# A change to a kernel

A Trainium2 kernel in raw Bass. Each change is traced through the code before it is run; then its result is given, and at the end why.

## The inputs

From the reference program:

~~~python
D_MODEL = 2048
BATCH = 1
SEQ = 1024
DEPTH = 1
CHUNK = 64
N_MEM = 256
EPS = 1e-6
A_HEADS = 16
A_KV_HEADS = 2
A_HEAD_DIM = 64
WINDOW = 128
WINDOW_CHUNKS = WINDOW // CHUNK
A_WIDTH = A_HEADS * A_HEAD_DIM
B_HEADS = 4
B_HEAD_DIM = 128
B_WIDTH = B_HEADS * B_HEAD_DIM
IDX_HEADS = 4
IDX_DIM = 64
TOPK_MAX = 256
Q_BLOCK = 128
C_HEADS = 4
C_HEAD_DIM = 128
C_WIDTH = C_HEADS * C_HEAD_DIM
MIX_WIDTH = A_WIDTH + B_WIDTH + C_WIDTH
N_BUCKETS = 32
MAX_DISTANCE = 1024
N_BIAS_HEADS = A_HEADS + B_HEADS
SPLIT_SIZES = (A_WIDTH, A_KV_HEADS * A_HEAD_DIM, A_KV_HEADS * A_HEAD_DIM,
               B_WIDTH, B_WIDTH, B_WIDTH,
               IDX_HEADS * IDX_DIM, IDX_DIM, IDX_HEADS,
               C_WIDTH, MIX_WIDTH)
IN_WIDTH = sum(SPLIT_SIZES)
kernel_name = "hybrid_chunk_causal_swa_dsa_memory_block"
_drawn_inputs = setup_inputs
def setup_inputs(seed: int = 0) -> dict:
    key = jax.random.key(seed)
    ks = jax.random.split(key, 10)
    f32 = jnp.float32
    x = jax.random.normal(ks[0], (BATCH, SEQ, D_MODEL), f32)
    mem = jax.random.normal(ks[1], (BATCH, N_MEM, D_MODEL), f32)
    g_norm = 1.0 + 0.01 * jax.random.normal(ks[2], (DEPTH, D_MODEL), f32)
    w_in = jax.random.normal(ks[3], (DEPTH, D_MODEL, IN_WIDTH), f32) * D_MODEL ** -0.5
    sinks = jax.random.normal(ks[4], (DEPTH, A_HEADS), f32)
    rel_bias = 0.5 * jax.random.normal(ks[5], (N_BUCKETS, N_BIAS_HEADS), f32)
    g_mem = 1.0 + 0.01 * jax.random.normal(ks[6], (DEPTH, D_MODEL), f32)
    w_mem_kv = jax.random.normal(ks[7], (DEPTH, D_MODEL, 2 * C_WIDTH), f32) * D_MODEL ** -0.5
    w_out = jax.random.normal(ks[8], (DEPTH, MIX_WIDTH, D_MODEL), f32) * MIX_WIDTH ** -0.5
    g_final = 1.0 + 0.01 * jax.random.normal(ks[9], (D_MODEL,), f32)
    return {"x": x, "mem": mem, "g_norm": g_norm, "w_in": w_in, "sinks": sinks,
            "rel_bias": rel_bias, "g_mem": g_mem, "w_mem_kv": w_mem_kv,
            "w_out": w_out, "g_final": g_final}
def setup_inputs(seed=0):
    import zlib
    import numpy as np
    out = dict(_drawn_inputs(seed))
    spreads = {}
    factors = {'g_norm': 8.0, 'sinks': 8.0, 'g_mem': 8.0, 'g_final': 5.571}
    for name, (base, spread) in spreads.items():
        noise = np.random.default_rng([zlib.crc32(name.encode()), seed]).standard_normal(out[name].shape)
        drawn = base * np.exp(spread * noise) if base else spread * noise
        out[name] = __import__('jax').numpy.asarray(drawn.astype(out[name].dtype))
    for name, factor in factors.items():
        out[name] = (out[name] * factor).astype(out[name].dtype)
    return out
~~~

## The kernel

This version passes the check below. Parts that the changes do not touch are left out, as marked.

~~~python
import math
from contextlib import ExitStack
import concourse.bass as bass
from concourse import mybir
F32 = mybir.dt.float32
F32R = mybir.dt.float32r
BF16 = mybir.dt.bfloat16
ALU = mybir.AluOpType
ACT = mybir.ActivationFunctionType
AX = mybir.AxisListType
P = 128
SEQ, D = 1024, 2048
KT = D // P
NB = SEQ // P
NMEM = 256
EPS = 1e-6
CHUNK = 64
TOPK = 256
ROUNDS = TOPK // 8
NBUCKET, MAXDIST = 32, 1024
AH, BH, CH = 16, 4, 4
A_SCALE = 64 ** -0.5
BC_SCALE = 128 ** -0.5
MASKED = -3.0e38
TAKEN = -3.3e38
BELOW_MASKED = -3.2e38
C_AQ, C_AK, C_AV = 0, 1024, 1152
C_BQ, C_BK, C_BV = 1280, 1792, 2304
C_IQ, C_IK = 2816, 3072
C_CQ, C_GATE = 3140, 3652
IKW = 68
MEM_TILES = 8
T_AK, T_AV, T_IQ, T_IK, T_Q0 = 8, 9, 10, 12, 13
T_LOOP = 14
T_B = T_LOOP + 24
T_BHEAD = T_B + 2
T_ALL = T_BHEAD + 13
N_OUT = 4 * T_ALL
B_POS = [0, 3, 6, 10, 14, 18, 22, 26]
B_LAST = [0, 2, 4, 6, 9, 12, 15, 18]
def bucket_edges():
    half, exact = NBUCKET // 2, NBUCKET // 4
    def bucket(rel):
        n = abs(rel)
        if n < exact:
            b = n
        else:
            b = min(half - 1, exact + int(math.log(n / exact) / math.log(MAXDIST / exact) * (half - exact)))
        return b + (half if rel > 0 else 0)
    out, first = [], -(SEQ - 1)
# ... lines 51 to 55 left out
def mix_tile(m):
    return m + 12 if m < 4 else m - 4
class Semaphores:
    def __init__(self, sem):
# ... lines 60 to 68 left out
        self.ta_done = sem("ta_done")
        self.ident_zero = sem("ident_zero")
        self.ident_ready = sem("ident_ready")
        self.zeroed = sem("zeroed")
# ... lines 73 to 84 left out
        self.w_low = sem("w_low")
        self.w_used = sem("w_used")
        self.pg_free = sem("pg_free")
        self.pq_free = sem("pq_free")
        self.stage_ready = sem("stage_ready")
        self.v_turned = sem("v_turned")
        self.kz_copied = sem("kz_copied")
        self.kz_moved = sem("kz_moved")
        self.kz1_copied = sem("kz1_copied")
        self.kz1_moved = sem("kz1_moved")
        self.ikz_copied = sem("ikz_copied")
        self.ikz_moved = sem("ikz_moved")
        self.iwT_ready = sem("iwT_ready")
# ... lines 98 to 113 left out
        self.biasA_loaded = sem("biasA_loaded")
        self.sink_ready = sem("sink_ready")
        self.memkv_ready = sem("memkv_ready")
        self.logits_ready = sem("logits_ready")
        self.S_biased = sem("S_biased")
        self.S_max = sem("S_max")
# ... lines 120 to 126 left out
        self.ot_copied = sem("ot_copied")
        self.yf_ready = sem("yf_ready")
        self.y_high = sem("y_high")
        self.y_low = sem("y_low")
        self.y_free = sem("y_free")
# ... lines 132 to 146 left out
def hybrid_layer(nc, x, mem, g_norm, w_in, sinks, rel_bias, g_mem, w_mem_kv, w_out, g_final, out):
    ctx = ExitStack()
    with ctx:
        def dram(name, shape, dt=F32):
            return nc.dram_tensor(name, shape, dt, kind="Internal").ap()
        VA_LEN, VB_LEN = 384, 1152
        va_dram = dram("va_dram", (AH, VA_LEN))
        vb_dram = dram("vb_dram", (BH, VB_LEN))
        ta_dram = dram("ta_dram", (AH, P, 256))
# ... lines 156 to 162 left out
        def at(name, shape, dt, offset):
            return nc.alloc_sbuf_tensor_at(name, shape, dt, offset=offset)
        def take(nbytes):
            end[0] += nbytes
            return end[0] - nbytes
        KB = 1024
# ... lines 169 to 182 left out
        SA = at("SA", [P, 3, 2, 257], F32, R3)
        SB = at("SB", [P, 2, SEQ], F32, R3)
        acc = at("acc", [P, 2, SEQ], F32, R3)
        av_stage = at("av_stage", [P, SEQ], F32, R3)
        PT = at("PT", [P, SEQ], F32, R3 + 8 * KB)
        relu_s = at("relu_s", [P, 2, SEQ], F32, R3 + 8 * KB)
        W = at("W", [P, SEQ], F32, R3 + 12 * KB)
        iwT = at("iwT", [P, SEQ], F32, R3 + 12 * KB)
        bv_stage = at("bv_stage", [P, SEQ], F32, R3 + 12 * KB)
        oT = at("oT", [P, SEQ], F32, R3 + 16 * KB)
        yf = at("yf", [P, SEQ], F32, R3 + 20 * KB)
        iq = at("iq", [P, 2, SEQ], F32, R3 + 16 * KB)
        yhi_s = at("yhi_s", [P, SEQ], F32R, R3 + 24 * KB)
# ... lines 196 to 200 left out
        q0 = at("q0", [P, SEQ], F32, R4)
        kz = at("kz", [P, 2, SEQ], F32, R4 + 4 * KB)
# ... lines 203 to 205 left out
        ak = at("ak", [P, SEQ], F32, R4 + 12 * KB)
        biasB = at("biasB", [P, SEQ], F32, R4 + 12 * KB)
        x_res = at("x_res", [P, 4, 512], F32, R4)
        R5 = take(16 * KB)
        VA = at("VA", [AH, VA_LEN], F32, R5)
        VB = at("VB", [BH, VB_LEN], F32, R5 + 2 * KB)
        mk = at("mk", [P, CH, NMEM], F32, R5)
        bk0 = at("bk0", [P, SEQ], F32, R5)
        mv = at("mv", [P, 2, CH, P], F32, R5 + 4 * KB)
        bv0 = at("bv0", [P, NB, P], F32, R5 + 4 * KB)
        gx_b = at("gx_b", [P, D], F32, R5 + 8 * KB)
        av = at("av", [P, NB, P], F32, R5 + 8 * KB)
        bv1 = at("bv1", [P, NB, P], F32, R5 + 8 * KB)
        sg = at("sg", [P, SEQ], F32, R5 + 12 * KB)
        gf_b = at("gf_b", [P, D], F32, R5)
        R6 = take(6 * KB)
        biasA = at("biasA", [P, 2, 256], F32, R6)
        maskB = at("maskB", [P, 2, SEQ], BF16, R6)
        mask_s = at("mask_s", [P, SEQ], BF16, R6 + 4 * KB)
        mv_stage = at("mv_stage", [P, NMEM], F32, R6)
        mk_now = at("mk_now", [P, NMEM], F32, R6)
        mv_now = at("mv_now", [P, 2, P], F32, R6 + KB)
        sq_junk = at("sq_junk", [P, D], BF16, R6)
# ... lines 229 to 248 left out
        def pb(name):
            return ctx.enter_context(nc.psum_tensor(name, [P, 2, 512], F32))
        PG, PQ, L, TO = pb("PG"), pb("PQ"), pb("L"), pb("TO")
        PROJ = (PG, PQ)
        T, O = TO[:, 0, :], TO[:, 1, :]
        bank = [t[:, i, :] for t in (PG, PQ, L, TO) for i in range(2)]
        def wide(t):
            return t[:, :, :].rearrange("p a b -> p (a b)")
        s = Semaphores(lambda n: ctx.enter_context(nc.semaphore(n)))
        w_loaded = [ctx.enter_context(nc.semaphore(f"w_loaded{i}")) for i in range(4)]
        x_loaded = [ctx.enter_context(nc.semaphore(f"x_loaded{i}")) for i in range(2)]
        xres_loaded = [ctx.enter_context(nc.semaphore(f"xres_loaded{i}")) for i in range(4)]
        y_loaded = [ctx.enter_context(nc.semaphore(f"y_loaded{i}")) for i in range(15)]
# ... lines 262 to 270 left out
        def _(sp):
            def chunk(n, c, src, k=4, width=P, first=False):
                if not first:
                    sp.wait_ge(s.w_low, n - 3)
                dst = w_raw[:, c, 0:512].rearrange("p (k n) -> p k n", k=k)[:, :, 0:width]
                sp.dma_start(dst, src).then_inc(w_loaded[c], 16)
            def tile(t, view, col, width=P, first=False):
                for c in range(4):
                    chunk(4 * t + c, c, view[c, :, :, bass.ds(col, width)], width=width, first=first)
# ... lines 280 to 294 left out
            skew = bass.AP(va_dram.tensor, va_dram.offset + P - 1, [[VA_LEN, AH], [-1, P], [1, 256]])
            sp.dma_start(ta_dram, skew).then_inc(s.ta_built, 16)
            sp.wait_ge(s.vb_stored, 16)
            skew = bass.AP(vb_dram.tensor, vb_dram.offset + P - 1, [[VB_LEN, BH], [-1, P], [1, SEQ]])
# ... lines 299 to 306 left out
            ta_w = ta_dram.rearrange("h p k -> p h k")
            sp.dma_start(ta_w[0:CHUNK, :, 192:256], neg_src).then_inc(s.ta_done, 16)
            sp.dma_start(ta_w[CHUNK:P, :, 0:CHUNK], neg_src).then_inc(s.ta_done, 16)
            with sp.Fori(1, MEM_TILES) as t:
                tile(t, w_mem_v, t * P)
# ... lines 312 to 316 left out
            tile(T_Q0, w_in_v, C_CQ)
            with sp.Fori(0, 3) as i:
                tile(T_LOOP + 2 * i, w_in_v, C_GATE + 12 * P + i * P)
                tile(T_LOOP + 1 + 2 * i, w_in_v, C_CQ + P + i * P)
            tile(T_LOOP + 6, w_in_v, C_GATE + 15 * P)
            tile(T_LOOP + 7, w_in_v, C_AQ)
            with sp.Fori(0, 7) as i:
                tile(T_LOOP + 8 + 2 * i, w_in_v, C_GATE + i * P)
                tile(T_LOOP + 9 + 2 * i, w_in_v, C_AQ + P + i * P)
            tile(T_LOOP + 22, w_in_v, C_GATE + 7 * P)
            tile(T_LOOP + 23, w_in_v, C_BQ)
            tile(T_B, w_in_v, C_BK)
            tile(T_B + 1, w_in_v, C_BV)
            with sp.Fori(0, 3) as h:
                tile(T_BHEAD + 4 * h, w_in_v, C_GATE + 8 * P + h * P)
                tile(T_BHEAD + 4 * h + 1, w_in_v, C_BQ + P + h * P)
                tile(T_BHEAD + 4 * h + 2, w_in_v, C_BK + P + h * P)
                tile(T_BHEAD + 4 * h + 3, w_in_v, C_BV + P + h * P)
            tile(T_BHEAD + 12, w_in_v, C_GATE + 11 * P)
            def load_y(half, m):
                cols = slice(512 * half, 512 * half + 512)
                sp.dma_start(y_hi[:, m, cols].bitcast(F32), yhi_dram[m, :, cols].bitcast(F32)).then_inc(y_loaded[m], 16)
                sp.dma_start(y_lo[:, m, cols].bitcast(F32), ylo_dram[m, :, cols].bitcast(F32)).then_inc(y_loaded[m], 16)
            def load_residual(q, col, half):
                for j in range(4):
                    if not (isinstance(q, int) and q == 0):
                        sp.wait_ge(s.out_free, 8 + 4 * (q - 1) + j + 1)
                    sp.dma_start(x_res[:, j, :], x_v[4 * half + j, :, bass.ds(col, 512)]).then_inc(xres_loaded[j], 16)
            def out_chunk(q, m, col):
                chunk(N_OUT + 16 * q + m, m % 4, w_out_v[mix_tile(m), :, bass.ds(col, 512)], k=1, width=512)
            for m in range(16):
                out_chunk(0, m, 0)
                if m == 0:
                    sp.wait_ge(s.y_free, 32 * 16)
                if m < 15:
                    if m % 4 == 0:
                        sp.wait_ge(s.w_used, 4 * T_ALL - 4 + m // 4 + 1)
                    load_y(0, m)
            sp.wait_ge(s.logits_ready, 8 * 16)
            sp.wait_ge(s.sg_ready, 1)
            load_residual(0, 0, 0)
            def out_loads(q, col, half, y_from=15):
                for m in range(16):
                    if m == 8:
                        load_residual(q, col, half)
                    out_chunk(q, m, col)
                    if m % 2 == 0 and y_from + m // 2 < 15:
                        load_y(1, y_from + m // 2)
# ... lines 365 to 372 left out
        def _(pool):
            pool.memset(ident[:, :], 0.0).then_inc(s.ident_zero, 1)
            pool.wait_ge(s.ident_zero, 1)
            pool.affine_select(out=ident[:, :], in_=ident[:, :], compare_op=ALU.not_equal, fill=1.0, base=0,
                               pattern=[[-1, P]], channel_multiplier=1).then_inc(s.ident_ready, 1)
            def low(n, c):
                pool.wait_ge(s.w_high, n + 1)
                pool.tensor_tensor(w_lo[:, c, :], w_raw[:, c, :], w_hi[:, c, :].bitcast(F32), ALU.subtract)\
                    .then_inc(s.w_low, 1)
# ... lines 382 to 386 left out
            def normalise(g, b, kind):
                pool.wait_ge(s.recip_ready, g + 1)
                if kind == "A":
                    k0 = P if b == 0 else 0
                    for e in range(2):
                        v = SA[:, b % 3, e, k0:256]
                        last = pool.tensor_tensor(v, v, rec[:, b, e:e + 1].to_broadcast([P, 256 - k0]), ALU.mult)
                else:
                    w = NMEM if kind == "C" else P * (b + 1)
                    v = SA[:, b % 3, 0, 0:w] if kind == "C" else SB[:, b % 2, 0:w]
                    last = pool.tensor_tensor(v, v, rec[:, b, 0:1].to_broadcast([P, w]), ALU.mult)
                last.then_inc(s.norm_ready, 1)
            def gated(m, pg_count):
                pool.wait_ge(s.ot_copied, 8 * m + 8)
                pool.wait_ge(s.pg_free, pg_count)
                pool.tensor_tensor(yf[:, :], oT[:, :], sg[:, :], ALU.mult).then_inc(s.yf_ready, 1)
            def y_low(m):
                pool.wait_ge(s.y_high, m + 1)
                pool.tensor_tensor(ylo_s[:, :], yf[:, :], yhi_s[:, :].bitcast(F32), ALU.subtract)\
                    .then_inc(s.y_low, 1)
            def mix(m, kind):
                for slot in range(16):
                    if slot % 2 == 0:
                        low(4 * T_LOOP + 8 * m + slot // 2 + 3, (slot // 2 + 3) % 4)
                    if 1 <= slot <= 8:
                        normalise(8 * m + slot - 1, slot - 1, kind)
                    if slot == 13:
                        gated(m, m + 8)
                    if slot == 15:
                        y_low(m)
# ... lines 417 to 420 left out
            for n in range(4 * T_B, 4 * T_BHEAD):
                low(n + 3, (n + 3) % 4)
            def head(h, pos, last=False):
                m = 12 + h
                for slot in range(24 if last else 32):
# ... lines 426 to 439 left out
            def y_last(half):
                cols = slice(512 * half, 512 * half + 512)
                pool.wait_ge(s.ot_copied, 8 * 15 + 4 + 4 * half)
                pool.wait_ge(s.sg_ready, 1)
                pool.tensor_tensor(yf[:, cols], oT[:, cols], sg[:, cols], ALU.mult).then_inc(s.yf_ready, 1)
                pool.wait_ge(s.y_high, 16 + half)
                pool.tensor_tensor(y_lo[:, 15, cols], yf[:, cols], y_hi[:, 15, cols].bitcast(F32), ALU.subtract)\
                    .then_inc(s.y_low, 1)
# ... lines 448 to 456 left out
        def store_scores(act, b):
            act.wait_ge(s.isc_done, b - 1)
            w = isc_width[b - 2]
            act.dma_start(isc_dram[b - 2, :, 0:w], acc[:, b % 2, 0:w]).then_inc(isc_stored[b % 2], 16)
        @block.scalar
        def _(act):
            def norm_root(j, e, raw):
                act.activation(sq_junk[:, :], raw, ACT.Square, accum_out=ssq[:, e:e + 1]).then_inc(s.sq_done, 1)
                act.wait_ge(s.ms_done, j + 1)
                act.activation(rms[:, e:e + 1], ms[:, e:e + 1], ACT.Sqrt).then_inc(s.rt_done, 1)
            def norm_high(j, e, dst, col):
                for kg in range(4):
                    act.wait_ge(s.turned, 4 * j + kg + 1)
                    act.activation(dst[:, 4 * kg:4 * kg + 4, bass.ds(col, P)],
                                   bank[4 * e + kg].rearrange("p (k t) -> p k t", k=4), ACT.Copy).then_inc(s.tr_hi, 1)
# ... lines 472 to 490 left out
            def high(t, c, first=False):
                act.wait_ge(w_loaded[c], 16 * t + 16)
                if not first:
                    act.wait_ge(s.w_used, 4 * t + c - 3)
                act.activation(w_hi[:, c, :], w_raw[:, c, :], ACT.Copy).then_inc(s.w_high, 1)
            def highs_ahead(t, c):
                if c == 0:
                    high(t, 3)
                else:
                    high(t + 1, c - 1)
            for c in range(3):
                high(0, c, first=True)
            def tile_highs(t):
                for c in range(4):
                    if isinstance(t, int) and t == 0 and c == 0:
                        high(0, 3, first=True)
                    else:
                        highs_ahead(t, c)
# ... lines 509 to 524 left out
            def values(t, stage, dst, count):
                p = PROJ[t % 2]
                act.wait_ge(s.w_used, 4 * t + 4)
                act.activation(stage[:, :], wide(p), ACT.Copy).then_inc(s.stage_ready, 1)
                act.wait_ge(s.v_turned, count)
                act.activation(dst[:, :, :].rearrange("p k d -> p (k d)"), wide(p), ACT.Copy)\
                   .then_inc(proj_free[t % 2], 1)
# ... lines 532 to 548 left out
            act.wait_ge(s.ikz_copied, 1)
            act.dma_start(ikz[CHUNK:P, 1, :], ikz[0:CHUNK, 0, :]).then_inc(s.ikz_moved, 16)
            act.wait_ge(s.iw_turned, 1)
            for slot in range(8):
# ... lines 553 to 565 left out
            act.wait_ge(s.w_used, 4 * T_Q0 + 4)
            act.activation(q0[:, :], wide(PQ), ACT.Copy).then_inc(s.pq_free, 1)
            act.wait_ge(s.isc_st0, 48)
            act.wait_ge(s.isc_st1, 48)
            def gate_exp(m, t):
                act.wait_ge(s.w_used, 4 * t + 4)
                act.activation(sg[:, :], wide(PG), ACT.Exp, scale=-1.0).then_inc(s.gate_exp, 1)
            def probs(g, b, kind):
                act.wait_ge(s.neg_ready, g + 1)
# ... lines 575 to 588 left out
            def turned_probs(g, b, kind):
                act.wait_ge(s.pt_ready, g + 1)
                a, z = (0, 256) if kind == "C" else (256 if b == 0 else 0, 512)
                act.activation(PT[:, a:z], T[:, a:z], ACT.Copy).then_inc(s.pt_copied, 1)
            def head_out(g, b):
                act.wait_ge(s.ot_ready, g + 1)
                act.activation(oT[:, P * b:P * b + P], O[:, 0:P], ACT.Copy).then_inc(s.ot_copied, 1)
            def y_high(m):
                act.wait_ge(s.yf_ready, m + 1)
                act.wait_ge(s.y_free, 32 * m + 32)
                act.activation(yhi_s[:, :], yf[:, :], ACT.Copy).then_inc(s.y_high, 1)
            def y_row(dst, m):
                return dst[bass.ds(m, 1), :, :].rearrange("o p t -> (o p) t").bitcast(F32)
            def y_store(m):
                act.wait_ge(s.y_low, m + 1)
                act.dma_start(y_row(yhi_dram, m), yhi_s[:, :].bitcast(F32)).then_inc(s.y_free, 16)
                act.dma_start(y_row(ylo_dram, m), ylo_s[:, :].bitcast(F32)).then_inc(s.y_free, 16)
            def mix(m, kind, pair=None, width=0):
                for slot in range(17):
                    if slot == 0 and kind == "A":
                        act.wait_ge(s.ta_done, 32)
                        act.wait_ge(s.S_max, 8 * m)
                        act.dma_start(biasA[:, :, :], ta_dram[bass.ds(2 * (m - 4), 2), :, :]
                                      .rearrange("h p k -> p h k")).then_inc(s.biasA_loaded, 16)
                    if slot == 0 and kind == "C":
                        act.activation(mk_now[:, :], mk[:, bass.ds(m, 1), :].rearrange("p o n -> p (o n)"), ACT.Copy)
                        act.activation(mv_now[:, :, :], mv[:, :, bass.ds(m, 1), :].rearrange("p k o d -> p k (o d)"),
                                       ACT.Copy).then_inc(s.memkv_ready, 1)
                    if 4 <= slot <= 11:
                        turned_probs(8 * m + slot - 4, slot - 4, kind)
                    if 5 <= slot <= 12:
                        head_out(8 * m + slot - 5, slot - 5)
                    if 1 <= slot <= 8:
                        probs(8 * m + slot - 1, slot - 1, kind)
                    if slot == 1 and pair is not None:
                        act.wait_ge(s.mask_done, pair + 1)
                        act.dma_start(mask_dram[pair, :, 0:width], mask_s[:, 0:width]).then_inc(s.mask_stored, 16)
                        act.dma_start(W[:, 0:width], isc_dram[pair, :, 0:width]).then_inc(s.W_loaded, 16)
                    if slot % 2 == 0 and slot < 16:
                        c = slot // 2
                        highs_ahead(T_LOOP + 2 * m + c // 4, c % 4)
                    if slot == 8:
                        gate_exp(m, T_LOOP + 2 * m)
                act.wait_ge(s.w_used, 4 * (T_LOOP + 2 * m + 2))
                act.activation(q0[:, :], wide(PQ), ACT.Copy).then_inc(s.pq_free, 1)
                y_high(m)
                y_store(m)
            for kind, lo, width in (("C", 0, 512), ("A", 2, 768), ("A", 4, 1024)):
                if lo == 4:
                    act.activation(kz[CHUNK:P, 1, :], ak[CHUNK:P, :], ACT.Copy).then_inc(s.kz1_copied, 1)
                    act.dma_start(kz[0:CHUNK, 0, :], ak[CHUNK:P, :]).then_inc(s.kz_moved, 16)
                if lo == 0:
                    act.wait_ge(s.kz_moved, 16)
                with act.Fori(lo, lo + 2) as pair:
                    mix(2 * pair, kind, pair, width)
                    mix(2 * pair + 1, kind)
            act.wait_ge(s.mask_done, 7)
            act.dma_start(mask_dram[6, :, :], mask_s[:, :]).then_inc(s.mask_stored, 16)
            tile_highs(T_B)
            act.wait_ge(s.w_used, 4 * T_B + 4)
            act.activation(bk0[:, :], wide(PG), ACT.Copy).then_inc(s.pg_free, 1)
            tile_highs(T_B + 1)
            def stage_values(t):
                act.wait_ge(s.w_used, 4 * t + 4)
                act.activation(bv_stage[:, :], wide(PQ), ACT.Copy).then_inc(s.stage_ready, 1)
            stage_values(T_B + 1)
            act.wait_ge(s.mask_stored, 16 * 7)
            def head(h, pos):
                m = 12 + h
                last = h == BH - 1
                def load_mask(b):
                    src = mask_dram[max(0, b - 1), :, P:3 * P] if b == 1 else mask_dram[max(0, b - 1), :, 0:P * (b + 1)]
                    act.dma_start(maskB[:, b % 2, 0:P * (b + 1)], src).then_inc((s.mask_ld0, s.mask_ld1)[b % 2], 16)
                act.wait_ge(s.S_max, 8 * m)
                if h == 0:
                    act.wait_ge(s.tb_built, 16)
                act.dma_start(biasB[:, :], tb_dram[h]).then_inc(s.biasB_loaded, 16)
                load_mask(0)
                load_mask(1)
                for slot in range(25 if last else 33):
                    if slot == 2:
                        act.wait_ge(s.v_turned, 6 + h)
                        act.activation((bv0, bv1)[h % 2][:, :, :].rearrange("p k d -> p (k d)"), wide(PQ), ACT.Copy)\
                           .then_inc(s.pq_free, 1)
                    for b in range(NB):
                        two = b >= 4
                        if slot == pos[b] + 4:
                            act.wait_ge(s.bpt_ready, 12 * h + (2 * b - 4 if two else b) + 1)
                            n = P * min(4, b + 1)
                            act.activation(PT[:, 0:n], T[:, 0:n], ACT.Copy).then_inc(s.bpt_copied, 1)
                        if slot == pos[b] + 5 and two:
                            act.wait_ge(s.bpt_ready, 12 * h + 2 * b - 4 + 2)
                            n = P * (b - 3)
                            act.activation(PT[:, 512:512 + n], T[:, 0:n], ACT.Copy).then_inc(s.bpt_copied, 1)
                        if slot == pos[b] + 6:
                            head_out(8 * m + b, b)
# ... lines 685 to 688 left out
                    if last and slot == 8:
                        gate_exp(m, T_BHEAD + 4 * h)
                        act.activation(gate_last[:, :], wide(PG), ACT.Copy).then_inc(s.pg_free, 1)
                    if slot % 2 == 0 and slot < (8 if last else 32):
                        c = slot // 2
# ... lines 694 to 701 left out
                    if slot == 16 and not last:
                        act.wait_ge(s.w_used, 4 * (T_BHEAD + 4 * h + 2))
                        act.activation((q0, q1)[(h + 1) % 2][:, :], wide(PQ), ACT.Copy).then_inc(s.pq_free, 1)
                    if slot == 24 and not last:
                        act.wait_ge(s.w_used, 4 * (T_BHEAD + 4 * h + 3))
                        act.activation((bk0, bk1)[(h + 1) % 2][:, :], wide(PG), ACT.Copy).then_inc(s.pg_free, 1)
                if last:
                    y_last(1)
                else:
                    stage_values(T_BHEAD + 4 * h + 3)
                    y_high(m)
                    y_store(m)
            def y_last(half):
                act.wait_ge(s.yf_ready, 16 + half)
                cols = slice(512 * half, 512 * half + 512)
                act.activation(y_hi[:, 15, cols], yf[:, cols], ACT.Copy).then_inc(s.y_high, 1)
            for h in range(BH - 1):
                head(h, B_POS)
            head(BH - 1, B_LAST)
            def roots(half):
                act.wait_ge(s.fin_ms, half + 1)
                act.activation(rms[:, 0:4], ms[:, 0:4], ACT.Sqrt).then_inc(s.fin_rt, 1)
            def store_out(half):
                for j in range(4):
                    act.wait_ge(s.fin_done, 4 * half + j + 1)
                    act.dma_start(out_v[4 * half + j], h_res[:, j, :]).then_inc(s.out_stored, 16)
            def squares(q, n):
                for j in range(4):
                    act.wait_ge(s.out_free, 8 + 4 * q + j + 1)
                    act.activation(sq_junk[:, 512 * j:512 * j + 512], h_res[:, j, bass.ds(n * 512, 512)], ACT.Square,
                                   accum_out=ssq[:, bass.ds(4 * j + n, 1)]).then_inc(s.sq_out, 1)
            def out_n(q, n, first=False, last=False):
                for k in range(3, 16 if last else 19):
                    high(T_ALL + 4 * q + k // 4, k % 4)
                    if k == 7:
                        squares(q - 1, 3 if first else n - 1)
                    if k == 8 and first:
                        roots(0)
                    if k == 12 and first:
                        store_out(0)
# ... lines 742 to 752 left out
        def _(dve):
            def carry():
                dve.memset(pace[:, :], 0.0)
# ... lines 756 to 774 left out
            def normed(j, e, raw, g):
                dve.wait_ge(s.sq_done, j + 1)
                dve.tensor_scalar(ms[:, e:e + 1], ssq[:, e:e + 1], 1.0 / D, EPS, ALU.mult, ALU.add)\
                   .then_inc(s.ms_done, 1)
                dve.wait_ge(s.rt_done, j + 1)
                dve.reciprocal(rstd[:, e:e + 1], rms[:, e:e + 1]).then_inc(s.rstd_done, 1)
                refine(slice(e, e + 1), 4 * j)
                dve.scalar_tensor_tensor(out=raw, in0=raw, scalar=rstd[:, e:e + 1], in1=g, op0=ALU.mult,
                                         op1=ALU.mult).then_inc(s.normed, 1)
            def refine(cols, done):
                dve.wait_ge(s.rstd_done, done + 1)
                dve.tensor_tensor(rfix[:, cols], rstd[:, cols], rstd[:, cols], ALU.mult).then_inc(s.rstd_done, 1)
                dve.wait_ge(s.rstd_done, done + 2)
                carry()
                dve.scalar_tensor_tensor(out=rfix[:, cols], in0=rfix[:, cols], scalar=-0.5, in1=ms[:, cols],
                                         op0=ALU.mult, op1=ALU.mult).then_inc(s.rstd_done, 1)
                dve.wait_ge(s.rstd_done, done + 3)
                carry()
                dve.scalar_tensor_tensor(out=rstd[:, cols], in0=rfix[:, cols], scalar=1.5, in1=rstd[:, cols],
                                         op0=ALU.add, op1=ALU.mult).then_inc(s.rstd_done, 1)
                dve.wait_ge(s.rstd_done, done + 4)
            def norm_low(j, e, hi, lo, col):
                for kg in range(4):
                    dve.wait_ge(s.tr_hi, 4 * j + kg + 1)
                    dve.tensor_tensor(lo[:, 4 * kg:4 * kg + 4, bass.ds(col, P)],
                                      bank[4 * e + kg].rearrange("p (k t) -> p k t", k=4),
                                      hi[:, 4 * kg:4 * kg + 4, bass.ds(col, P)].bitcast(F32), ALU.subtract)\
                       .then_inc(s.tr_lo, 1)
# ... lines 803 to 866 left out
            ROUNDS_AT = [[max(0, slot - 2) for slot in range(17)]]
# ... lines 868 to 871 left out
            def negated(g, b, n, scale):
                dve.wait_ge(s.S_max, g + 1)
                dve.tensor_scalar(neg[:, b, 0:n], mx[:, b, 0:n], -scale, None, ALU.mult).then_inc(s.neg_ready, 1)
            def maxima(m, b, kind):
                g = 8 * m + b
                dve.wait_ge(s.logits_ready, g + 1)
                if kind == "C":
                    dve.tensor_reduce(mx[:, b, 0:1], L[:, b % 2, 0:NMEM], AX.X, ALU.max).then_inc(s.S_max, 1)
                    negated(g, b, 1, BC_SCALE)
                else:
                    k0 = P if b == 0 else 0
                    if b == 0:
                        dve.wait_ge(s.biasA_loaded, 16 * (m - 3))
                    dve.tensor_copy(SA[:, b % 3, :, 256:257].rearrange("p e o -> p (e o)"), sink_now[:, :])
                    for e in range(2):
                        last = dve.tensor_tensor_reduce(SA[:, b % 3, e, k0:256], L[:, b % 2, 256 * e + k0:256 * e + 256],
                                                        biasA[:, e, k0:256], 1.0, sink_now[:, e:e + 1], ALU.add,
                                                        ALU.max, mx[:, b, e:e + 1])
                    last.then_inc(s.S_max, 1)
                    negated(g, b, 2, A_SCALE)
            def reciprocals(g, b, n):
                dve.wait_ge(s.probs_ready, g + 1)
                dve.reciprocal(rec[:, b, 0:n], den[:, b, 0:n]).then_inc(s.recip_ready, 1)
            def silu(m, part, gate=wide(PG), done=s.pg_free):
                if part == 0:
                    dve.wait_ge(s.gate_exp, m + 1)
                    dve.tensor_scalar(sg[:, :], sg[:, :], 1.0, None, ALU.add).then_inc(s.gate_step, 1)
                elif part < 3:
                    if part == 1:
                        dve.wait_ge(s.gate_step, 3 * m + 1)
                    v = sg[:, 512 * part - 512:512 * part]
                    dve.reciprocal(v, v).then_inc(s.gate_step, 1)
                else:
                    dve.wait_ge(s.gate_step, 3 * m + 3)
                    dve.tensor_tensor(sg[:, :], gate, sg[:, :], ALU.mult).then_inc(done, 1)
            def mix(m, kind, pair, second, width):
                if kind == "A":
                    dve.wait_ge(s.S_max, 8 * m)
                    dve.tensor_copy(sink_now[:, :], sinks8[:, bass.ds(2 * (m - 4), 2)]).then_inc(s.sink_ready, 1)
                    dve.wait_ge(s.sink_ready, m - 2)
                for slot in range(16):
                    if slot < 8:
                        maxima(m, slot, kind)
                    for n in range(ROUNDS_AT[second][slot], ROUNDS_AT[second][slot + 1]):
                        choose(pair, n, width)
                    if 1 <= slot <= 8:
                        reciprocals(8 * m + slot - 1, slot - 1, 2 if kind == "A" else 1)
                    if 9 <= slot <= 12:
                        silu(m, slot - 9)
            for kind, lo, width in (("C", 0, 512), ("A", 2, 768), ("A", 4, 1024)):
                if lo == 2:
                    dve.wait_ge(s.sink_ready, 1)
                with dve.Fori(lo, lo + 2) as pair:
                    mix(2 * pair, kind, pair, False, width)
                    mix(2 * pair + 1, kind, pair, True, width)
            def head(h, pos):
                m = 12 + h
                for slot in range(32):
                    if slot in pos:
# ... lines 931 to 940 left out
                        dve.tensor_tensor_reduce(SB[:, b % 2, 0:w], SB[:, b % 2, 0:w], maskB[:, b % 2, 0:w], 1.0,
                                                 MASKED, ALU.add, ALU.max, mx[:, b, 0:1]).then_inc(s.S_max, 1)
                        negated(g, b, 1, BC_SCALE)
                    if slot - 1 in pos:
# ... lines 945 to 984 left out
        def _(pe):
            def turn(u, b, srcs, inc):
                for i, src in enumerate(srcs):
                    last = pe.transpose(b[:, P * i:P * i + P], src, ident[:, :])
                last.then_inc(inc, 1)
            def norm_turn(j, e, raw, first=False):
                pe.wait_ge(s.normed, j + 1)
                for kg in range(4):
                    if not first:
                        pe.wait_ge(s.tr_lo, 4 * j + kg - 7)
                    turn(0, bank[4 * e + kg], [raw[:, P * (4 * kg + i):P * (4 * kg + i) + P] for i in range(4)], s.turned)
# ... lines 996 to 1002 left out
            def three(dst, hi, lo, rhs_hi, rhs_lo, start, stop):
                for d, r in zip(dst, rhs_hi):
                    pe.matmul(d, hi, r, start=start, stop=False)
                for d, r in zip(dst, rhs_lo):
                    pe.matmul(d, hi, r, start=False, stop=False)
                for d, r in zip(dst, rhs_hi):
                    last = pe.matmul(d, lo, r, start=False, stop=stop)
                return last
            def begin(t, e, half_t):
                if not (isinstance(t, int) and t < 2):
                    pe.wait_ge(proj_free[e], half_t)
            def mem_tile(t, e, half_t):
                begin(t, e, half_t)
                for c in range(4):
                    pe.wait_ge(s.w_low, 4 * t + c + 1)
                    for i in range(4):
                        k = 4 * c + i
                        last = three([PROJ[e][:, 0, 0:NMEM]], w_hi[:, c, P * i:P * i + P], w_lo[:, c, P * i:P * i + P],
                                     [memT_hi[:, k, :]], [memT_lo[:, k, :]], k == 0, k == 15)
                    last.then_inc(s.w_used, 1)
# ... lines 1023 to 1036 left out
            def turn_values(e, stage, count, n=NB):
                pe.wait_ge(s.stage_ready, count)
                p = wide(PROJ[e])
                for i in range(n):
                    last = pe.transpose(p[:, P * i:P * i + P], stage[:, P * i:P * i + P], ident[:, :])
                last.then_inc(s.v_turned, 1)
# ... lines 1043 to 1059 left out
            for j in range(8):
                slot_of(T_Q0, 1, T_Q0 // 2, j)
                if j == 0:
                    pe.wait_ge(s.ikz_copied, 1)
                    pe.wait_ge(s.ikz_moved, 16)
                    pe.wait_ge(s.zeroed, 2)
                for u in range(3 * j, 3 * j + 3):
                    b, h = 2 + u // 4, u % 4
# ... lines 1068 to 1071 left out
                    dst = wide(L if u % 2 == 0 else TO)
                    for a in range(0, P * (b + 1), 512):
                        z = min(a + 512, P * (b + 1))
                        last = pe.matmul(dst[:, a:z], iq[:, h // 2, P * b:P * b + P], ikz[:, h % 2, a:z],
                                         start=True, stop=True)
                    last.then_inc(s.idx_ready, 1)
            def logits(m, b, kind):
                if kind == "C":
                    if b == 0:
                        pe.wait_ge(s.pq_free, m + 7)
                        pe.wait_ge(s.memkv_ready, m + 1)
                    if b >= 2:
                        pe.wait_ge(s.probs_ready, 8 * m + b - 1)
                    last = pe.matmul(L[:, b % 2, 0:NMEM], q0[:, P * b:P * b + P], mk_now[:, :], start=True, stop=True)
                else:
                    if b == 0:
                        pe.wait_ge(s.pq_free, m + 7)
                    if b >= 2:
                        pe.wait_ge(s.S_max, 8 * m + b - 1)
                    k0 = P if b == 0 else 0
                    a = P * (b - 1) + k0
                    dst = L[:, b % 2, :].rearrange("p (e k) -> p e k", e=2)[:, :, k0:256]
                    last = pe.matmul(dst, q0[:, P * b:P * b + P], kz[:, :, a:P * (b + 1)], start=True, stop=True)
                last.then_inc(s.logits_ready, 1)
            def turn_probs(m, b, kind):
                pe.wait_ge(s.norm_ready, 8 * m + b + 1)
                for kt in range(1 if kind == "A" and b == 0 else 0, 2):
                    for e in range(2 if kind == "A" else 1):
                        i = 2 * kt + e if kind == "A" else kt
                        last = pe.transpose(T[:, P * i:P * i + P], SA[:, b % 3, e, P * kt:P * kt + P], ident[:, :])
                last.then_inc(s.pt_ready, 1)
            def weigh(m, b, kind, group):
                pe.wait_ge(s.pt_copied, 8 * m + b + 1)
                if b >= 1:
# ... lines 1106 to 1118 left out
            def mix(m, kind, group):
                for slot in range(16):
                    t = T_LOOP + 2 * m + slot // 8
                    slot_of(t, slot // 8, m + 7, slot % 8)
                    if 4 <= slot <= 11:
                        weigh(m, slot - 4, kind, group)
                    if 3 <= slot <= 10:
                        turn_probs(m, slot - 3, kind)
                    if slot <= 7:
                        logits(m, slot, kind)
            with pe.Fori(0, 4) as m:
                mix(m, "C", 0)
            pe.wait_ge(s.kz_moved, 16)
            pe.wait_ge(s.zeroed, 1)
            with pe.Fori(4, 8) as m:
                mix(m, "A", 0)
            pe.wait_ge(s.kz1_copied, 1)
            pe.wait_ge(s.kz_moved, 32)
            with pe.Fori(8, 12) as m:
                mix(m, "A", 1)
            for t in (T_B, T_B + 1):
                for j in range(8):
                    slot_of(t, t % 2, t // 2, j)
            def out_step(q, e, half, k):
# ... lines 1143 to 1207 left out
            def out_tile(q, e, half):
                pe.wait_ge(s.out_free, 4 * q + 4)
                for k in range(16):
                    out_step(q, e, half, k)
# ... lines 1212 to 1219 left out
_INS = ["x", "mem", "g_norm", "w_in", "sinks", "rel_bias", "g_mem", "w_mem_kv", "w_out", "g_final"]
_OUTS = [((1, SEQ, D), "float32")]
def kernel(**inputs):
# ... lines 1223 to 1228 left out
    for name in _INS:
        a = _np.ascontiguousarray(inputs[name])
        arrays[f"in_{name}_dram"] = a
        args.append(nc.dram_tensor(f"in_{name}_dram", a.shape, _mybir.dt.from_np(a.dtype), kind="ExternalInput").ap())
    for i, (shape, dtype) in enumerate(_OUTS):
        dt = _mybir.dt.from_np(_np.dtype(dtype))
        args.append(nc.dram_tensor(f"out_{i}_dram", shape, dt, kind="ExternalOutput").ap())
# ... lines 1236 to 1240 left out
~~~

## The check

Each version is built for the chip and then run in the instruction-level simulator with its race detector on. The run must end, and the outputs must be finite and agree with the reference within bounds. A version can fail by a data race, a semaphore race, a deadlock, NaN or inf, wrong values, a read of memory that it has not written, or a refusal by the build. The simulator fills memory that was never written with NaN and refuses most reads of bytes that still belong to an earlier tile.

## Change 1, to the kernel above

~~~diff
--- before.py
+++ after.py
@@ -88,7 +88,6 @@
         self.pq_free = sem("pq_free")
         self.stage_ready = sem("stage_ready")
         self.v_turned = sem("v_turned")
-        self.kz_copied = sem("kz_copied")
         self.kz_moved = sem("kz_moved")
         self.kz1_copied = sem("kz1_copied")
         self.kz1_moved = sem("kz1_moved")
@@ -212,6 +211,7 @@
         mk = at("mk", [P, CH, NMEM], F32, R5)
         bk0 = at("bk0", [P, SEQ], F32, R5)
         mv = at("mv", [P, 2, CH, P], F32, R5 + 4 * KB)
+        kz1 = at("kz1", [P, 2, SEQ], F32, R5)
         bv0 = at("bv0", [P, NB, P], F32, R5 + 4 * KB)
         gx_b = at("gx_b", [P, D], F32, R5 + 8 * KB)
         av = at("av", [P, NB, P], F32, R5 + 8 * KB)
@@ -320,10 +320,17 @@
                 tile(T_LOOP + 1 + 2 * i, w_in_v, C_CQ + P + i * P)
             tile(T_LOOP + 6, w_in_v, C_GATE + 15 * P)
             tile(T_LOOP + 7, w_in_v, C_AQ)
+            sp.wait_ge(s.ta_done, 32)
+            def window_bias(i):
+                sp.wait_ge(s.S_max, 8 * i + 32)
+                sp.dma_start(biasA[:, :, :], ta_dram[bass.ds(2 * i, 2), :, :].rearrange("h p k -> p h k"))\
+                  .then_inc(s.biasA_loaded, 16)
             with sp.Fori(0, 7) as i:
                 tile(T_LOOP + 8 + 2 * i, w_in_v, C_GATE + i * P)
+                window_bias(i)
                 tile(T_LOOP + 9 + 2 * i, w_in_v, C_AQ + P + i * P)
             tile(T_LOOP + 22, w_in_v, C_GATE + 7 * P)
+            window_bias(7)
             tile(T_LOOP + 23, w_in_v, C_BQ)
             tile(T_B, w_in_v, C_BK)
             tile(T_B + 1, w_in_v, C_BV)
@@ -346,8 +353,8 @@
                 chunk(N_OUT + 16 * q + m, m % 4, w_out_v[mix_tile(m), :, bass.ds(col, 512)], k=1, width=512)
             for m in range(16):
                 out_chunk(0, m, 0)
-                if m == 0:
-                    sp.wait_ge(s.y_free, 32 * 16)
+                if m in (0, 14):
+                    sp.wait_ge(s.y_free, 32 * (15 if m == 0 else 16))
                 if m < 15:
                     if m % 4 == 0:
                         sp.wait_ge(s.w_used, 4 * T_ALL - 4 + m // 4 + 1)
@@ -400,6 +407,8 @@
                 pool.wait_ge(s.ot_copied, 8 * m + 8)
                 pool.wait_ge(s.pg_free, pg_count)
                 pool.tensor_tensor(yf[:, :], oT[:, :], sg[:, :], ALU.mult).then_inc(s.yf_ready, 1)
+                pool.wait_ge(s.y_free, 32 * m + 32)
+                pool.tensor_tensor(yhi_s[:, :], oT[:, :], sg[:, :], ALU.mult).then_inc(s.y_high, 1)
             def y_low(m):
                 pool.wait_ge(s.y_high, m + 1)
                 pool.tensor_tensor(ylo_s[:, :], yf[:, :], yhi_s[:, :].bitcast(F32), ALU.subtract)\
@@ -593,23 +602,16 @@
             def head_out(g, b):
                 act.wait_ge(s.ot_ready, g + 1)
                 act.activation(oT[:, P * b:P * b + P], O[:, 0:P], ACT.Copy).then_inc(s.ot_copied, 1)
-            def y_high(m):
-                act.wait_ge(s.yf_ready, m + 1)
-                act.wait_ge(s.y_free, 32 * m + 32)
-                act.activation(yhi_s[:, :], yf[:, :], ACT.Copy).then_inc(s.y_high, 1)
             def y_row(dst, m):
                 return dst[bass.ds(m, 1), :, :].rearrange("o p t -> (o p) t").bitcast(F32)
             def y_store(m):
                 act.wait_ge(s.y_low, m + 1)
                 act.dma_start(y_row(yhi_dram, m), yhi_s[:, :].bitcast(F32)).then_inc(s.y_free, 16)
                 act.dma_start(y_row(ylo_dram, m), ylo_s[:, :].bitcast(F32)).then_inc(s.y_free, 16)
-            def mix(m, kind, pair=None, width=0):
+            def mix(m, kind, pair=None, width=0, first=False):
                 for slot in range(17):
-                    if slot == 0 and kind == "A":
-                        act.wait_ge(s.ta_done, 32)
-                        act.wait_ge(s.S_max, 8 * m)
-                        act.dma_start(biasA[:, :, :], ta_dram[bass.ds(2 * (m - 4), 2), :, :]
-                                      .rearrange("h p k -> p h k")).then_inc(s.biasA_loaded, 16)
+                    if slot == 3 and not first:
+                        y_store(m - 1)
                     if slot == 0 and kind == "C":
                         act.activation(mk_now[:, :], mk[:, bass.ds(m, 1), :].rearrange("p o n -> p (o n)"), ACT.Copy)
                         act.activation(mv_now[:, :, :], mv[:, :, bass.ds(m, 1), :].rearrange("p k o d -> p k (o d)"),
@@ -631,17 +633,16 @@
                         gate_exp(m, T_LOOP + 2 * m)
                 act.wait_ge(s.w_used, 4 * (T_LOOP + 2 * m + 2))
                 act.activation(q0[:, :], wide(PQ), ACT.Copy).then_inc(s.pq_free, 1)
-                y_high(m)
-                y_store(m)
-            for kind, lo, width in (("C", 0, 512), ("A", 2, 768), ("A", 4, 1024)):
-                if lo == 4:
-                    act.activation(kz[CHUNK:P, 1, :], ak[CHUNK:P, :], ACT.Copy).then_inc(s.kz1_copied, 1)
-                    act.dma_start(kz[0:CHUNK, 0, :], ak[CHUNK:P, :]).then_inc(s.kz_moved, 16)
-                if lo == 0:
-                    act.wait_ge(s.kz_moved, 16)
+            act.wait_ge(s.kz_moved, 16)
+            for m in range(4):
+                mix(m, "C", pair=m // 2 if m % 2 == 0 else None, width=512, first=m == 0)
+            act.wait_ge(s.zeroed, 3)
+            act.activation(kz1[CHUNK:P, 1, :], ak[CHUNK:P, :], ACT.Copy).then_inc(s.kz1_copied, 1)
+            act.dma_start(kz1[0:CHUNK, 0, :], ak[CHUNK:P, :]).then_inc(s.kz1_moved, 16)
+            for lo, width in ((2, 768), (4, 1024)):
                 with act.Fori(lo, lo + 2) as pair:
-                    mix(2 * pair, kind, pair, width)
-                    mix(2 * pair + 1, kind)
+                    mix(2 * pair, "A", pair, width)
+                    mix(2 * pair + 1, "A")
             act.wait_ge(s.mask_done, 7)
             act.dma_start(mask_dram[6, :, :], mask_s[:, :]).then_inc(s.mask_stored, 16)
             tile_highs(T_B)
@@ -666,6 +667,8 @@
                 load_mask(0)
                 load_mask(1)
                 for slot in range(25 if last else 33):
+                    if slot == 3:
+                        y_store(m - 1)
                     if slot == 2:
                         act.wait_ge(s.v_turned, 6 + h)
                         act.activation((bv0, bv1)[h % 2][:, :, :].rearrange("p k d -> p (k d)"), wide(PQ), ACT.Copy)\
@@ -709,8 +712,6 @@
                     y_last(1)
                 else:
                     stage_values(T_BHEAD + 4 * h + 3)
-                    y_high(m)
-                    y_store(m)
             def y_last(half):
                 act.wait_ge(s.yf_ready, 16 + half)
                 cols = slice(512 * half, 512 * half + 512)
@@ -921,6 +922,9 @@
             for kind, lo, width in (("C", 0, 512), ("A", 2, 768), ("A", 4, 1024)):
                 if lo == 2:
                     dve.wait_ge(s.sink_ready, 1)
+                    dve.wait_ge(s.memkv_ready, 4)
+                    dve.memset(kz1[CHUNK:P, 0, :], 0.0)
+                    dve.memset(kz1[0:CHUNK, 1, :], 0.0).then_inc(s.zeroed, 1)
                 with dve.Fori(lo, lo + 2) as pair:
                     mix(2 * pair, kind, pair, False, width)
                     mix(2 * pair + 1, kind, pair, True, width)
@@ -1075,7 +1079,7 @@
                         last = pe.matmul(dst[:, a:z], iq[:, h // 2, P * b:P * b + P], ikz[:, h % 2, a:z],
                                          start=True, stop=True)
                     last.then_inc(s.idx_ready, 1)
-            def logits(m, b, kind):
+            def logits(m, b, kind, group):
                 if kind == "C":
                     if b == 0:
                         pe.wait_ge(s.pq_free, m + 7)
@@ -1091,7 +1095,7 @@
                     k0 = P if b == 0 else 0
                     a = P * (b - 1) + k0
                     dst = L[:, b % 2, :].rearrange("p (e k) -> p e k", e=2)[:, :, k0:256]
-                    last = pe.matmul(dst, q0[:, P * b:P * b + P], kz[:, :, a:P * (b + 1)], start=True, stop=True)
+                    last = pe.matmul(dst, q0[:, P * b:P * b + P], (kz, kz1)[group][:, :, a:P * (b + 1)], start=True, stop=True)
                 last.then_inc(s.logits_ready, 1)
             def turn_probs(m, b, kind):
                 pe.wait_ge(s.norm_ready, 8 * m + b + 1)
@@ -1125,7 +1129,7 @@
                     if 3 <= slot <= 10:
                         turn_probs(m, slot - 3, kind)
                     if slot <= 7:
-                        logits(m, slot, kind)
+                        logits(m, slot, kind, group)
             with pe.Fori(0, 4) as m:
                 mix(m, "C", 0)
             pe.wait_ge(s.kz_moved, 16)
@@ -1133,7 +1137,7 @@
             with pe.Fori(4, 8) as m:
                 mix(m, "A", 0)
             pe.wait_ge(s.kz1_copied, 1)
-            pe.wait_ge(s.kz_moved, 32)
+            pe.wait_ge(s.kz1_moved, 16)
             with pe.Fori(8, 12) as m:
                 mix(m, "A", 1)
             for t in (T_B, T_B + 1):
~~~

### Trace

1. Hunks in order.
 - `kz_copied` is dropped.
 - `kz1` [P,2,SEQ] F32 is placed at R5.
 - The `biasA` load moves to `sp` as `window_bias(i)`.
 - The `y_free` waits before `load_y` become 480 and 512.
 - Pool `gated` also writes `yhi_s` and increments `y_high`.
 - Act loses `y_high`, and `y_store(m - 1)` moves to slot 3 of the next mix or head.
 - Act's C mixes are unrolled, and the kz1 copy and DMA follow them.
 - DVE zeroes two quarters of `kz1` and increments `zeroed`.
 - PE `logits` picks `(kz, kz1)[group]` and waits on `kz1_moved`.

2. `kz_copied`: no printed line uses it. `kz1_moved` was already declared and now has one increment of 16 and one wait of 16. Any use of `kz_copied` in the left-out lines cannot be seen.

3. `kz1` bytes. Size is 2*1024*4 = 8 KiB, R5 to R5+8K. That covers `mk` (4*256*4 = 4 KiB) and `mv` (2*4*128*4 = 4 KiB) exactly, and it stops where `av` starts. Can the memset hit `mk` or `mv` while they are read? Their printed readers are the two slot-0 activations of each C mix, and the second increments `memkv_ready`. DVE waits `memkv_ready, 4`, so all four pairs are done, ScalarE being a strict FIFO. Act then waits `zeroed, 3`. The thresholds 1 and 2 on PE fit two earlier increments, whose lines are left out.

4. `kz1` contents. DVE fills [64:128, 0] and [0:64, 1]; act fills [64:128, 1], and the DMA fills [0:64, 0]. The four quarters cover the tile. PE waits `kz1_copied, 1`, which follows `zeroed, 3` in act's order, and `kz1_moved, 16`. Every byte is written before `logits(8, ...)`. The DMA reads `ak` after act has waited on DVE, which waited on act's own `memkv_ready`, so any earlier act write of `ak` has completed.

5. Later tenants of R5. `bk0` is written after `w_used` reaches 4*T_B+4, which PE reaches only after mix 11, so the last `kz1` read precedes it. `bv0` is written later still. `biasB` replaces `ak` after `S_max` 96, and those maxima need logits that followed `kz1_moved`. Those overlaps are ordered.

6. Could `zeroed, 3` deadlock? DVE reaches the memsets after its mix 3 and needs `memkv_ready` 4, issued at act's slot 0 of m=3. DVE's mix 3 needs act through `gate_exp` at slot 8, before act's wait. Nothing circular appears.

7. The y path. For m=0 Pool waits `y_free` 32, the same base that act used before. `y_store(0)` at mix 1 slot 3 raises it to 64, which Pool's `gated(1)` needs at Pool slot 13. At m=7 Pool needs 256, supplied by `y_store(6)` at act slot 3 of mix 7. At m=14 it needs 480, from `y_store(13)`. Pool's `y_low` waits `y_high` m+1, after both products.

8. Is `oT` overwritten while Pool reads it for the second product? Act's next `head_out` is at slot 5 of a mix or slot 6 of a head, and `y_store(m - 1)` at slot 3 waits `y_low` m, after both reads. `sg` is rewritten at slot 8. Both close on `act.wait_ge(s.y_low, m + 1)`. The last head's `y_high` count is 15 from Pool, then 16 and 17 from act, matching the waits `16 + half`. GpSimd reads SBUF only here, so the new operation has legal operands.

9. The y loads. Reading rows 0 to 13 needs `y_store(13)`, giving `y_free` 32*15 = 480; row 14 needs 512. Can early completions of store 14 fill the 480? Store 14 waits for Pool's `y_low(14)`, behind Pool's own `y_free` 480, so no. The addresses of `y_hi` and `y_lo` are left out.

10. `window_bias` counts. i=0 is m=4: `S_max` 32, `ta_dram` rows 0 and 1, `biasA_loaded` 16, which DVE awaits as 16*(4-3). i=3 is m=7: `S_max` 56, rows 6 and 7. i=7 is m=11: `S_max` 88, rows 14 and 15, load 128. Between A mixes the readers of `biasA` are the DVE reductions, whose last one increments `S_max`. Those reloads are ordered. `S_max` 8m does not need any later weight chunk, so SP's wait closes no cycle.

11. The first load has other tenants. `biasA` is [P,2,256] F32, 2048 bytes at R6. `mk_now` is R6 to R6+1K, and `mv_now` = `at("mv_now", [P, 2, P], F32, R6 + KB)` is R6+1K to R6+2K. So `biasA[:, 1, :]` lies exactly on `mv_now`. What orders the i=0 write after the last `mv_now` reads of mix 3? `mk_now` closes: its reads are the `logits` of m=3, ahead of `S_max` 32.

12. `mv_now` is the per-head value tile refreshed at each C mix's slot 0. Its consumer must be the product with the probabilities in `weigh`, whose matmul lines are left out. PE issues `weigh(m, slot - 4, ...)` at slots 4 to 11, so b=7 comes at slot 11. `weigh(3,7)` waits `pt_copied` 32, which follows `turn_probs`, `normalise`, `reciprocals`, `probs` and `negated` for g=31. All of these come after the `S_max` increment to 32. SP's explicit wait thus passes before the inputs of `weigh(3,7)` even exist.

13. Do SP's earlier waits supply the order? SP issues tile T_LOOP+8 first. Its chunk 3 has n = 4*(T_LOOP+8)+3 and waits `w_low` >= 4*(T_LOOP+8), which is Pool's low index 4*T_LOOP+31, issued in mix 3 slot 8 (24+4+3 = 31). In that slot `low` comes before `normalise(31)`. The matching act `high` is at act slot 8, after `head_out(8*3+3)` only. So SP knows of PE weights up to b=3, and b=4..7 remain unordered. `ta_done` 32 concerns DRAM only.

14. Before the change the load was at act's mix-4 slot 0, behind `head_out(31)` waiting `ot_ready` 32, which covered every `mv_now` read. That wait did not move with the DMA. The DMA page states that only a waited semaphore orders a DMA against other work, and SP waits on none that PE raises after `weigh(3,7)`.

15. PE's other changes: `group` is passed to `logits` everywhere, 0 for m=0..7 and 1 for m=8..11, matching the KV group. No fault is seen there.

16. Weighing. The handoffs of `kz1` and y close. The SP load of `biasA` for m=4 can write `mv_now` while the matmuls of mix 3, b=4..7, still read it. Neither side is ordered by any printed wait. The race detector should meet this before any value comparison; wrong values in `O` for those blocks rank second. The remaining doubt is the unseen body of `weigh` and the other left-out lines. The forecast is a data race on `mv_now`/`biasA`.

Verdict before the run: it fails with a data race (chance of passing: 6 in 100).

### Result

The version failed with a data race.

~~~text
RaceCondition: Single-core race (core 0)
WRITE(biasA_97) without proper synchronization with prior op READ(mv_now_102) which is PE instruction #2031, but this WRITE is only synchronized with PE instructions through #2002. The current op is SDMA packets on HWDGE queue of SP (qSPDynamicHW) engines 0,1,2,3,4,5,6,7,8,9,10,11,12,13,14,15 (#113 on engine 0).
Prior Instruction I-7757 :  PE Matmult wait:S[ot_copied]>=R[PE_tmp_7689] out=[dt.float32@TO_set+512:[[1024, 128], [1, 128]]] in=[dt.float32@PT_64_set:[[1024, 128], [1, 128]], dt.float32@mv_now_102_set:[[256, 128], [1, 128]]] start_tensor_calc=True stop_tensor_calc=False tile_size=(128, 128) tile_position=(0, 0) 
Current Instruction I-416 :  SP DMACopy out=[dt.float32@biasA_97_set:[[512, 128], [256, 2], [1, 256]], R64[SP_bcreg0_lo:SP_bcreg0_hi]] in=[dt.float32@ta_dram_set:R[SP_tmp_414][[256, 128], [32768, 2], [1, 256]], R64[SP_bcreg0_lo:SP_bcreg0_hi]] queue=qSPDynamicHW mode=Copy oob_is_err=True cce_op=AluOpType.bypass single_packet=False ant_dge_precooked=True  update:S[biasA_loaded]+=16
~~~

## Trying a fix

Steps 11 to 14 found this. The WRITE is window_bias(0) filling biasA_97 on SP's queue; the prior READ of mv_now_102 is PE #2031, a weigh matmul of mix 3, while SP's waits reach only PE #2002.

~~~diff
--- before.py
+++ after.py
@@ -324,4 +324,5 @@
             def window_bias(i):
                 sp.wait_ge(s.S_max, 8 * i + 32)
+                sp.wait_ge(s.ot_ready, 32)
                 sp.dma_start(biasA[:, :, :], ta_dram[bass.ds(2 * i, 2), :, :].rearrange("h p k -> p h k"))\
                   .then_inc(s.biasA_loaded, 16)
~~~

Count 32 of ot_ready likely ends weigh(3, 7), as head_out(31) relies on, so all mv_now reads precede the first load; later loads find it met. SP waits after issuing tile T_LOOP + 8, whose chunks 0 to 2 act needs in mix 3, so no cycle appears. Placed before that tile, the wait would deadlock. The remaining risk is a second fault behind this one, among left-out addresses or the moved y stores. Chance of passing: 80 in 100.

The patched version passed the check.

The run confirms that the added wait clears the reported race and brings no deadlock or second fault in the simulator; the patched version was not run on a chip. It cures the fault. It gives up the first load's overlap with the tail of mix 3, and tile `T_LOOP + 9` queues behind that wait. That count 32 ends `weigh(3, 7)` was inferred from `head_out`, because the increment is left out.

## Why change 1 failed

The rule that decides the case comes from the code and the message: a write over shared bytes must be ordered after the last reader of what they held. In the passing kernel ScalarE issued this load at slot 0 of mix 4, behind `act.wait_ge(s.ot_ready, g + 1)` in `head_out(31)`. A chip would be exposed too: the Trainium skill's architecture page calls unsynced concurrent access to the same memory a real hazard.

The trace in hindsight. The forecast was right, with the right cause. Steps 11 to 13 decided it, and the message settles step 12's doubt over the body of `weigh`.

Step 14 is false in "The DMA page states that only a waited semaphore orders a DMA against other work": that page says the completion semaphore orders one DMA after another; the general hazard between engines stands on the architecture page.

Steps 2, 3 and 9 touched left-out lines. The patched version passes with the `kz1` and y handoffs unchanged, so those closed suspicions stand in the simulator.

To carry over. When a load moves to another engine's queue, list every tenant of the destination bytes and check that the new queue is ordered after each tenant's last use, by its own wait or by a chain of waits; here the old queue's position behind `head_out` had supplied that order, and `s.S_max` did not.
